# A change to a kernel

A Trainium2 kernel in raw Bass. Each change is traced through the code before it is run; then its result is given, and at the end why.

## The inputs

From the reference program:

~~~python
D_MODEL = 1024
BATCH = 1
SEQ = 1024
DEPTH = 1
DEC_BATCH = 8
DEC_SEQ = 8
PAST_LEN = 2048
PAGE_SIZE = 128
HEAD_DIM = 64
A_WIDTH = D_MODEL // 2
N_HEADS_A = A_WIDTH // HEAD_DIM
IDX_HEADS = 4
IDX_DIM = 64
IDX_SCALE = (IDX_HEADS * IDX_DIM) ** -0.5
ATT_SCALE = HEAD_DIM ** -0.5
TOPK_MAX = 256
Q_BLOCK = 128
REL_BUCKETS = 32
REL_MAX_DIST = 128
HEAD_B = 64
B_WIDTH = D_MODEL // 2
N_HEADS_B = B_WIDTH // HEAD_B
D_DECAY = 64
D_AAA = 64
D_GATE = 128
GN_EPS = 64e-5
D_FF = 4 * D_MODEL
RMS_EPS = 1e-6
RWKV_SPLIT = (B_WIDTH, D_DECAY, B_WIDTH, B_WIDTH, D_AAA, D_GATE)
RWKV_COLS = 3 * B_WIDTH + D_DECAY + D_AAA + D_GATE
RWKV_OFF = 3 * A_WIDTH + IDX_HEADS * IDX_DIM + IDX_DIM + IDX_HEADS
SPLIT_SIZES = (A_WIDTH, A_WIDTH, A_WIDTH, IDX_HEADS * IDX_DIM, IDX_DIM, IDX_HEADS, RWKV_COLS, D_MODEL, D_MODEL)
N_COLS = RWKV_OFF + RWKV_COLS + 2 * D_MODEL
kernel_name = 'hybrid_dsa_rwkv7_gated_step'
~~~

The reference program's inputs, by name, type and shape:

~~~text
x_prompt: float32 [1, 1024, 1024]
x_sample: float32 [8, 8, 1024]
cache_k: float32 [160, 128, 8, 64]
cache_v: float32 [160, 128, 8, 64]
cache_idx_k: float32 [160, 128, 64]
state_wkv: float32 [8, 8, 64, 64]
state_shift: float32 [8, 1024]
page_table: int32 [8, 16]
rel_bias: float32 [32, 8]
norm_mix: float32 [1024]
w_in: float32 [1024, 5700]
rwkv_mu: float32 [1792]
rwkv_w0: float32 [512]
rwkv_w2: float32 [64, 512]
rwkv_a0: float32 [512]
rwkv_a2: float32 [64, 512]
rwkv_g2: float32 [128, 512]
rwkv_k_k: float32 [512]
rwkv_k_a: float32 [512]
rwkv_r_k: float32 [8, 64]
rwkv_ln_w: float32 [512]
rwkv_ln_b: float32 [512]
w_branch_a: float32 [512, 1024]
w_branch_b: float32 [512, 1024]
w_out: float32 [1024, 1024]
norm_mlp: float32 [1024]
w_mlp_in: float32 [1024, 4096]
w_mlp_out: float32 [4096, 1024]
norm_final: float32 [1024]
~~~

## The kernel

This version passes the check below. Parts that the changes do not touch are left out, as marked.

~~~python
import itertools
from contextlib import ExitStack
import concourse.bass as bass
import numpy as np
from concourse import mybir
F32 = mybir.dt.float32
BF16 = mybir.dt.bfloat16
I32 = mybir.dt.int32
ALU = mybir.AluOpType
ACT = mybir.ActivationFunctionType
AX = mybir.AxisListType
ds = bass.ds
D = 1024
KO = D // 128
TP = 1024
NB, ST = 8, 8
TS = NB * ST
NT = TP + TS
NTX = NT + NB
PAST, PAGE = 2048, 128
NPG = PAST // PAGE
HA, DH = 8, 64
HP = HA // 2
# ... lines 24 to 28 left out
W_RW = 1860
W_R, W_WD, W_RK, W_RV, W_AD, W_GD = (W_RW + o for o in (0, 512, 576, 1088, 1600, 1664))
W_GA, W_GB = 3652, 4676
B_QI, B_KI, B_R, B_RK, B_RV, B_LO, B_GD, B_Q, B_K, B_V, NBLK = 0, 2, 3, 7, 11, 15, 16, 17, 21, 25, 29
# ... lines 33 to 43 left out
    def sb(self, name, shape, dt=F32, stack=None):
        return (stack or self.stack).enter_context(self.nc.sbuf_tensor(self._name(name), shape, dt))
    def ps(self, name, shape, stack):
        return stack.enter_context(self.nc.psum_tensor(self._name(name), shape, F32))
    def sem(self, name):
        self.sems.append(self.counts.enter_context(self.nc.semaphore(self._name(name))))
        return self.sems[-1]
# ... lines 51 to 56 left out
                def _(sp):
                    for s in self.sems:
                        sp.sem_clear(s)
    def dram(self, name, shape, dt=F32):
        return self.nc.dram_tensor(name, shape, dt, kind="Internal").ap()
class Chain:
    def __init__(self, eng, sem):
        self.eng, self.sem, self.n, self.seen = eng, sem, 0, 0
    def mark(self, ins):
        self.n += 1
        ins.then_inc(self.sem, 1)
# ... lines 68 to 71 left out
    def done(self, ins):
        self.mark(ins)
        self.wait()
# ... lines 75 to 86 left out
        def _(pool):
            nc.gpsimd.memset(p.ident[:, :], 0.0).then_inc(s, 1)
            nc.gpsimd.memset(p.halves[:, :], 0.0).then_inc(s, 1)
            nc.gpsimd.memset(p.ones[:, :], 1.0).then_inc(s, 1)
            pool.wait_ge(s, 3)
            nc.gpsimd.affine_select(out=p.ident[:, :], in_=p.ident[:, :], compare_op=ALU.not_equal, fill=1.0,
                                    base=0, pattern=[[-1, 128]], channel_multiplier=1).then_inc(s, 1)
            pool.wait_ge(s, 4)
            nc.gpsimd.memset(p.halves[0:64, 0:64], 1.0).then_inc(s, 1)
            pool.wait_ge(s, 5)
            nc.gpsimd.memset(p.halves[64:128, 64:128], 1.0).then_inc(s, 1)
            pool.wait_ge(s, 6)
def settle(p, eng, name):
    eng.sem_inc(p.settled[name])
def load_x(nc, p, x_prompt, x_sample, state_shift):
# ... lines 102 to 105 left out
    turned, kept = p.sem("x_turned"), p.sem("xT_kept")
# ... lines 107 to 109 left out
    xs = x_sample.rearrange("b t d -> (b t) d")
    with own, nc.Block() as block:
# ... lines 112 to 147 left out
        def evacuate(eng, copy, half):
            def one(n, b, rows):
                eng.wait_ge(turned, n + 1)
                src = ps[:, b, half, :].rearrange("p (k t) -> p k t", k=4)[:, :, 0:rows]
# ... lines 152 to 157 left out
        def _(act):
            evacuate(act, nc.scalar.copy, 0)
        @block.vector
        def _(dve):
            evacuate(dve, nc.vector.tensor_copy, 1)
def norm_t(nc, p, x, gain, out=None):
# ... lines 164 to 170 left out
    g_in, squared, summed, rooted, chain = (p.sem(n) for n in ("gain_in", "squared", "summed", "rooted", "norm_chain"))
    with own, nc.Block() as block:
        @block.sync
        def _(sp):
            with nc.allow_non_contiguous_dma(reason="one gain per channel"):
                sp.dma_start(g[:, :], gain.rearrange("(k p) -> p k", p=128)).then_inc(g_in, 16)
        @block.gpsimd
        def _(pool):
            nc.gpsimd.memset(eps[:, :], 1e-6).then_inc(g_in, 1)
# ... lines 180 to 194 left out
        def _(pe):
            n = 0
            for c, (t0, w) in enumerate(CH):
                for k in range(KO):
                    pe.wait_ge(squared, n + 1)
                    nc.tensor.matmul(ps[:, c, 0:w], p.ones[:, :], sq[:, n % 4, 0:w], start=(k == 0),
                                     stop=(k == KO - 1)).then_inc(summed, 1)
                    n += 1
        @block.vector
        def _(dve):
            chain_ = Chain(dve, chain)
            dve.wait_ge(g_in, 17)
            for c, (t0, w) in enumerate(CH):
                dve.wait_ge(rooted, c + 1)
                chain_.done(nc.vector.reciprocal(rs[:, c, 0:w], rs[:, c, 0:w]))
                for k in range(KO):
                    chain_.mark(nc.vector.scalar_tensor_tensor(
                        out=out[:, k, t0:t0 + w], in0=x[:, k, t0:t0 + w], scalar=g[:, k:k + 1],
                        in1=rs[:, c, 0:w], op0=ALU.mult, op1=ALU.mult))
            chain_.wait()
NI = TP // 128
SEARCHED = [i for i in range(NI) if (i + 1) * 128 > TOPK]
S_OFF = {i: sum((j + 1) * 128 for j in SEARCHED if j < i) for i in SEARCHED}
S_ALL = sum((i + 1) * 128 for i in SEARCHED)
M_OFF = [sum((j + 1) * 128 for j in range(i)) for i in range(NI + 1)]
NKS = PAST + TS
def causal_masks(nc, p, stack):
# ... lines 222 to 224 left out
    with nc.Block() as block:
        @block.gpsimd
        def _(pool):
# ... lines 228 to 233 left out
            nc.gpsimd.affine_select(out=v, in_=v, compare_op=ALU.is_ge, fill=NEG, base=0,
                                    pattern=[[-ST, NB], [-1, ST]], channel_multiplier=1).then_inc(s, 1)
            pool.wait_ge(s, 4)
            nc.gpsimd.affine_select(out=v, in_=v, compare_op=ALU.is_ge, fill=NEG, base=ST - 1,
# ... lines 238 to 244 stand in the diff
    SLOTS, RING = 4, 4
    w = sb("w_pr", [128, SLOTS, KO * 128])
    stage = sb("stage_pr", [128, 2, NTX])
    qi, kw = sb("qi", [128, 2, NTX]), sb("kw", [68, NTX])
    ki = sb("ki", [128, NT])
    rel = sb("relu_dots", [128, RING, 512])
    pt = sb("page_ids", [1, NB * NPG], I32)
    pages = sb("idx_pages", [128, NB, NPG * 64])
    kt = sb("idx_keys_T", [128, 2, TP])
    qw = sb("qi_and_weights", [128, 2 * IH, TS])
# ... lines 255 to 278 stand in the diff
    page_in = [[p.sem(f"ps_page_in{b}_{by}") for by in ("sp", "act")] for b in range(NB)]
# ... lines 280 to 288 stand in the diff
    NU = len(units)
    tiles = [(j, 128, p.sc[:, S_OFF[i]:S_OFF[i] + (i + 1) * 128]) for j, i in enumerate(SEARCHED)]
# ... lines 291 to 297 stand in the diff
            .then_inc(page_in[b][by], 16)
    with own, nc.Block() as block:
        @block.sync
        def _(sp):
            def weights():
                for n, (parts, _, _) in enumerate(blocks):
# ... lines 304 to 306 left out
                    for c0, src in parts:
                        dst = w[:, n % SLOTS, :].rearrange("p (k c) -> p k c", k=KO)[:, :, c0:c0 + src.shape[1]]
                        sp.dma_start(dst, src.rearrange("(k p) c -> p k c", p=128)).then_inc(w_ready[n % SLOTS], 16)
            def key_pages():
# ... lines 311 to 317 stand in the diff
                sp.dma_start(pt[:, :], page_table.rearrange("b (o g) -> o (b g)", o=1)).then_inc(S["pt_in"], 16)
# ... lines 319 to 324 stand in the diff
                sp.dma_start(shift_sample, last[1:1 + NB, :]).then_inc(S["last_out"], 16)
                yield 18.0
                sp.wait_ge(S["kw_stored"], 16)
                for e in range(2):
                    sp.dma_start(ki[64 * e:64 * e + 64, :], p.proj[B_KI, 0:64, 0:NT]).then_inc(S["ki_in"], 16)
# ... lines 330 to 335 left out
                sp.dma_start(p.bias_d.rearrange("h p m -> p h m"), eb[:, :, :]).then_inc(S["nb_kept"], 16)
                yield NEW + 1.0
                sp.wait_ge(S["q_stored"], 32)
                for h in range(IH):
                    for e in range(2):
                        src = p.proj[B_QI + h // 2, 64 * (h % 2):64 * (h % 2) + 64, TP:NT]
# ... lines 342 to 347 stand in the diff
            sp.wait_ge(S["s_mask"], 1)
            for h in range(2):
                sp.dma_start(p.msk_d[:, h * ST:h * ST + ST, :], msk[:, :]).then_inc(S["m_kept"], 16)
            sp.wait_ge(S["m_kept"], 32)
            sp.wait_ge(S["h_kept"], 16)
# ... lines 353 to 358 stand in the diff
            def project():
                loads = [0] * SLOTS
                for n, (parts, width, _) in enumerate(blocks):
                    loads[n % SLOTS] += len(parts)
                    wk = w[:, n % SLOTS, :].rearrange("p (k c) -> p k c", k=KO)
                    for c, (t0, m) in enumerate(CHX):
                        q = 3 * n + c
                        for half in range(2):
# ... lines 367 to 369 left out
                            if half == 0 and q >= 2:
                                pe.wait_ge(S["kept"], q - 1)
# ... lines 372 to 416 left out
            def turn_pages(b, half):
# ... lines 418 to 422 left out
                else:
                    pe.wait_ge(S["kt_made"], 2 * b + half - 1)
# ... lines 425 to 428 left out
            def dots_past(b):
                s = b % 2
                pe.wait_ge(S["kt_made"], 2 * b + 2)
                pe.wait_ge(S["staged"], b + 1)
                if b >= 2:
                    pe.wait_ge(S["weighed"], 2 * b - 2)
                for g in range(NPG):
                    r0 = 64 * (g % 2)
                    o = s * 256 + (g // 2) * 32
                    ins = MM(B[:, 2 + g % 2, o:o + 32], kt[r0:r0 + 64, s, (g // 2) * 128:(g // 2) * 128 + 128],
# ... lines 439 to 452 stand in the diff
                        pe.wait_ge(S["scores_kept"], q - 1)
# ... lines 454 to 457 left out
            weave(project(), bias(), turn_last(), turn_kw(), dots_new(), past())
        @block.scalar
# ... lines 460 to 466 stand in the diff
                        act.wait_ge(S["made"], q + 1)
                        if n == 0:
# ... lines 469 to 479 stand in the diff
            def keep_last():
                yield 10.5
                act.wait_ge(S["last_turned"], 1)
                nc.scalar.copy(last[:, :], B[0:1 + NB, 2:4, :].rearrange("p a c -> p (a c)")).then_inc(S["last_kept"], 1)
            def key_pages():
                yield 0.0
                act.wait_ge(S["pt_in"], 16)
                for n, (b, g) in enumerate((b, g) for b in range(NB) for g in BY_ACT):
                    yield 1.2 * n
                    load_page(act, b, g, 1)
            def relu():
# ... lines 491 to 496 stand in the diff
                    nc.scalar.activation(rel[0:m, u % RING, 0:n], B[0:m, u % RING, 0:n], ACT.Relu).then_inc(S["relued"], 1)
# ... lines 498 to 511 stand in the diff
            ch = Chain(dve, S["chain"])
            ch.mark(V.memset(cnt[:, :], 0.0))
            ch.mark(V.memset(zeros[:, :], 0.0))
            ch.mark(V.memset(p.lo[TS:128, nj - 1:nj], 0.0))
            ch.done(V.memset(p.hi[TS:128, nj - 1:nj], 0.0))
            V.memset(eb[:, :, NE:NW], 0.0).then_inc(S["nb_sub"], 1)
# ... lines 518 to 524 left out
            for g in range(3):
# ... lines 526 to 528 left out
                src = B[0:r, g % 2, 0:a * 128].rearrange("p (a c) -> p a c", a=a)[:, :, 0:68]
                V.tensor_copy(kn[0:r, 4 * g:4 * g + a, :], src).then_inc(S["kw_rows"], 1)
# ... lines 531 to 570 left out
                V.tensor_copy(p.ss[0:TS, q * 512:q * 512 + 512], B[0:TS, 4 + q % 2, :]).then_inc(S["scores_kept"], 1)
# ... lines 572 to 597 left out
            for i in range(NI):
                if i not in SEARCHED:
# ... lines 600 to 606 stand in the diff
                ch.mark(nc.vector.scalar_tensor_tensor(out=t, in0=x, scalar=p.lo[0:m, j:j + 1], in1=a,
                                                       op0=ALU.is_gt, op1=ALU.subtract))
# ... lines 609 to 614 left out
                out = msk[:, :] if i is None else p.mask[:, M_OFF[i]:M_OFF[i + 1]]
                ins = nc.vector.tensor_scalar(out, a, 1.0, -NEG, ALU.subtract, ALU.mult)
                if i is None:
                    ins.then_inc(S["s_mask"], 1)
                else:
                    ch.done(ins)
RD = -float(np.exp(-0.5))
VECS = ("w0", "a0", "k_k", "k_a", "r_k", "ln_w", "ln_b", "mu_r", "mu_k", "mu_v")
CK = 64
NC = TP // CK
LV = 5
def rwkv_constants():
# ... lines 627 to 634 left out
    half = lambda m: np.concatenate([m[0:64, 0:64], m[0:64, 0:64]], 0)
# ... lines 636 to 651 left out
def rwkv(nc, p, a, wkv_prompt, wkv_sample, const_d):
    own = ExitStack()
    w_in = a["w_in"]
    def sb(name, shape, dt=F32):
        return p.sb(name, shape, dt, stack=own)
    _, at = rwkv_constants()
    cst = sb("rwkv_const", [128, max(e for _, e in at.values())])
    def const(n):
# ... lines 660 to 669 stand in the diff
    lw, av, c, c2 = (sb(n, [128, NT]) for n in ("log_decay", "a_rate", "cum", "cum_before"))
    e1, e2, e3 = c, c2, lw
    kk, nrm, kn = (sb(n, [128, NT]) for n in ("kk", "kk_norm", "k_new"))
    bon, y = sb("bonus", [128, NT]), dif[2]
# ... lines 674 to 704 left out
    GB, TB, AVB, WXB, EB, SB, YB = 0, 1, 2, 3, 4, 6, 7
# ... lines 706 to 708 left out
    ROUND = {
# ... lines 710 to 716 left out
        "s_kept": NC - 1, "y1_made": 2, "y1_kept": 2, "so_made": 1, "so_kept": 1,
# ... lines 718 to 724 stand in the diff
    HS = [slice(64 * h, 64 * h + 64) for h in range(2)]
    Q = [slice(32 * q, 32 * q + 32) for q in range(4)]
    CROSS = ((0, 0), (1, 1), (0, 1), (1, 0))
    def mix_parts(x, d):
        xs_, ds_ = x[:, TP:NT].rearrange("p (b t) -> p b t", b=NB), d[:, TP:NT].rearrange("p (b t) -> p b t", b=NB)
        return [(d[:, 1:TP], x[:, 0:TP - 1], x[:, 1:TP]), (ds_[:, :, 1:ST], xs_[:, :, 0:ST - 1], xs_[:, :, 1:ST]),
                (ds_[:, :, 0], x[:, NT:NTX], xs_[:, :, 0])]
    def state(c_):
        return nf[:, 0, :] if c_ == 1 else st[:, c_, :]
# ... lines 734 to 754 stand in the diff
                    sp.wait_ge(S["bon_done"], i * 3)
                    sp.wait_ge(S["turned"], i * NI)
                    sp.wait_ge(S["s_turned"], i)
                for dst, blk, n in ((raw[1], B_RK, "raw_k"), (raw[0], B_R, "raw_r"), (raw[2], B_RV, "raw_v")):
                    sp.dma_start(dst[:, :], p.proj[blk + i]).then_inc(S[n], 16)
            def load_states(i):
                if i:
                    sp.wait_ge(S["out_s"], i * 32)
                for h in range(2):
# ... lines 764 to 769 stand in the diff
                    load_raw(i + 1)
# ... lines 771 to 785 left out
        def _(pool):
            ch = Chain(pool, S["pool"])
            ch.done(nc.gpsimd.memset(eps_gn[:, :], 64e-5))
            ch.done(nc.gpsimd.memset(xw[:, :, :], 0.0))
            for i in range(HP):
                if i:
                    pool.wait_ge(S["round_made"], i)
                for x_, d, n in ((raw[0], dif[0], "raw_r"), (raw[2], dif[2], "raw_v")):
                    pool.wait_ge(S[n], i * 16 + 16)
                    for o, i0, i1 in mix_parts(x_, d):
                        nc.gpsimd.tensor_tensor(o, i0, i1, ALU.subtract).then_inc(S["pool_dif"], 1)
                    nc.gpsimd.tensor_scalar(d[:, 0:1], x_[:, 0:1], -1.0, None, ALU.mult).then_inc(S["pool_dif"], 1)
        @block.tensor
        def _(pe):
            MM = nc.tensor.matmul
            steps = iter([(n, k) for n in range(NU) for k in range(KO)])
            def gate(count):
                for n, k in itertools.islice(steps, count):
                    w = CH[n // (2 * KO)][1]
                    if k == 0:
                        pe.wait_ge(gate_w[n % 2], 16 * (n // 2) + 16)
                        if n % (2 * KO) == 0:
                            pe.wait_ge(S["h_in"], 16 * (n // (2 * KO)) + 16)
                        if n:
                            pe.wait_ge(S["gate_kept"], n)
                    ins = MM(B[:, GB, 0:w], gw[:, n % 2, k, :], hc[:, k, 0:w], start=(k == 0), stop=(k == KO - 1))
                    if k == KO - 1:
                        ins.then_inc(S["gate_made"], 1)
            def prelude(i):
# ... lines 815 to 831 left out
                gate(16)
                pe.wait_ge(S["act_sa"], i * 6 + 6)
                pe.wait_ge(S["rk_made"], i + 1)
# ... lines 835 to 841 stand in the diff
                for t in (2 * g, 2 * g + 1):
# ... lines 843 to 1041 left out
            def normalise(i):
# ... lines 1043 to 1054 left out
                for c_, (t0, w) in enumerate(CH):
# ... lines 1056 to 1065 stand in the diff
                for g in range(4):
                    products(i, g)
                for l in range(LV):
                    for L in range(2):
                        level_p(i, L, l)
                    if l < 2:
# ... lines 1072 to 1083 stand in the diff
                    last_x(i, L)
# ... lines 1085 to 1102 left out
                for step in range(4, 9):
# ... lines 1104 to 1107 left out
                    if step < 8:
                        gate(2)
                normalise(i)
# ... lines 1111 to 1120 stand in the diff
                act.dma_start(gw[:, n % 2, :, :], w_in[:, col:col + 128].rearrange("(k p) c -> p k c", p=128))\
                    .then_inc(gate_w[n % 2], 16)
            def load_h(c_):
                t0, w = CH[c_]
                act.dma_start(hc[:, :, 0:w], p.h_d[:, :, t0:t0 + w].rearrange("k p t -> p k t")).then_inc(S["h_in"], 16)
            def keep_gate(n):
                c_, m = divmod(n, 2 * KO)
                t0, w = CH[c_]
                act.wait_ge(S["gate_made"], n + 1)
# ... lines 1130 to 1133 left out
                nc.scalar.activation(gr[:, n % 2, 0:w], B[:, GB, 0:w], ACT.Sigmoid).then_inc(S["gate_kept"], 1)
# ... lines 1135 to 1138 left out
            def prelude(i):
# ... lines 1140 to 1157 left out
                keep_gate(12 * i + 1)
                act.wait_ge(S["c_ready"], i + 1)
                nc.scalar.activation(f[:, :], fa[:, :], ACT.Exp).then_inc(S["act_exp"], 1)
                nc.scalar.activation(e2[:, :], c2[:, :], ACT.Exp).then_inc(S["act_exp"], 1)
# ... lines 1162 to 1168 stand in the diff
                if t >= 4:
# ... lines 1170 to 1176 left out
            def keep_values(i, g):
                act.wait_ge(S["av_made"], i * 4 + g + 1)
                src = B[:, AVB, (g % 2) * 256:(g % 2) * 256 + 256].rearrange("p (j c) -> p j c", j=4)
                nc.scalar.copy(wa[:, g % 2, :, 0:64], src).then_inc(S["av_kept"], 1)
# ... lines 1181 to 1200 left out
            def keep_y(i, g):
                act.wait_ge(S["rp_kept"], i * 4 + g + 1)
                dst = y[:, g * 256:g * 256 + 256].rearrange("p (t e c) -> p e t c", t=2, e=2)
                src = B[:, EB:EB + 2, 384:512].rearrange("p e (t c) -> p e t c", t=2)
                nc.scalar.copy(dst, src).then_inc(S["y0_kept"], 1)
# ... lines 1206 to 1209 left out
            for i in range(HP):
# ... lines 1211 to 1220 stand in the diff
                    assemble(i, L)
# ... lines 1222 to 1242 left out
                nc.scalar.copy(y[:, TP:NT], B[:, 5, 0:TS]).then_inc(S["s_yk"], 1)
# ... lines 1244 to 1256 left out
            keep_gate(NU - 1)
            for b in range(2):
                act.wait_ge(gate_out[b], 16 * (NU // 2))
        @block.vector
# ... lines 1261 to 1267 stand in the diff
                ch.done(V.tensor_scalar(d[:, 0:1], x[:, 0:1], -1.0, None, ALU.mult))
                return V.scalar_tensor_tensor(out=x[:, 0:NT], in0=d[:, :], scalar=mu, in1=x[:, 0:NT], op0=ALU.mult,
                                              op1=ALU.add)
            def prelude(i):
# ... lines 1272 to 1276 left out
                ch.mark(V.scalar_tensor_tensor(out=r, in0=dif[0][:, :], scalar=vs[:, 7:8], in1=r, op0=ALU.mult,
                                               op1=ALU.add))
                ch.mark(V.scalar_tensor_tensor(out=v, in0=dif[2][:, :], scalar=vs[:, 9:10], in1=v, op0=ALU.mult,
# ... lines 1280 to 1285 stand in the diff
                ch.done(V.tensor_tensor(cp, cp, mm[:, :].rearrange("p (t o) -> p t o", o=1)
                                        .to_broadcast([128, NC, CK]), ALU.subtract))
                ch.mark(V.tensor_tensor(fa[:, 0:NC - 1], cp[:, 0:NC - 1, CK - 1], mm[:, 1:NC], ALU.add))
                ch.mark(V.tensor_copy(fa[:, NC - 1:NC], c[:, TP - 1:TP]))
                ch.mark(V.tensor_copy(fa[:, NC:NC + NB], c[:, TP + ST - 1:NT:ST]))
                ch.done(V.tensor_tensor(c2[:, :], c[:, :], lw[:, :], ALU.subtract))
                dve.sem_inc(S["c_ready"])
# ... lines 1293 to 1377 left out
            def sample(i, step):
# ... lines 1379 to 1427 left out
                elif step == 7:
# ... lines 1429 to 1435 left out
                    V.tensor_tensor(y[:, TP:NT], y[:, TP:NT], B[:, 4, 0:TS], ALU.add).then_inc(S["s_ya"], 1)
            def normalise(i):
# ... lines 1438 to 1450 left out
                for c_, (t0, w) in enumerate(CH):
# ... lines 1452 to 1464 stand in the diff
                    keep_products(i, g)
# ... lines 1466 to 1488 left out
BUCKETS, MAX_DIST = 32, 128
NE, NW = 383, 384
SCALE = DH ** -0.5
def bucket_one_hot():
# ... lines 1493 to 1496 left out
    one = (np.arange(BUCKETS)[:, None] == b[None, :]).astype(np.float32)
    return np.ascontiguousarray(one[:, ::-1])
def weave(*streams):
    ahead = [[next(s), n, s] for n, s in enumerate(streams)]
    while ahead:
        first = min(ahead)
        try:
            first[0] = next(first[2])
        except StopIteration:
            ahead.remove(first)
# ... lines 1507 to 1509 left out
def attention(nc, p, k_prompt, v_prompt, k_sample, v_sample, cache_k, cache_v, page_table):
    own = ExitStack()
    def sb(name, shape, dt=F32):
        return p.sb(name, shape, dt, stack=own)
# ... lines 1514 to 1537 left out
    T = p.ps("turn_ps", [128, 512], own)
# ... lines 1539 to 1542 left out
    OS, BK = M[:, 0:128], M[:, 128:256]
# ... lines 1544 to 1547 left out
    number = {t: n for n, t in enumerate(turns)}
# ... lines 1549 to 1554 left out
    S = {n: p.sem("at_" + n) for n in names}
    k_in = [p.sem(f"at_k_in{j}") for j in range(2)]
    v_in = [p.sem(f"at_v_in{j}") for j in range(NQ)]
    HS = [slice(64 * h, 64 * h + 64) for h in range(2)]
# ... lines 1559 to 1870 left out
            def keep_keys():
                for J in range(NB * NQ):
                    b, j = divmod(J, NQ)
                    for c in (1, 3):
                        yield b + 0.2 * j + 0.05 * c + 0.001
                        act.wait_ge(S["k_turned"], J * HP + c + 1)
                        if J >= 2:
                            act.wait_ge(S["scored"], J - 1)
                        nc.scalar.copy(ktb[:, J % 2, c, :], KT[:, 1, :]).then_inc(S["kt_act"], 1)
# ... lines 1880 to 1940 left out
                V.tensor_scalar(ng[:, s:s + 1], mx[:, h, 0:1], last, -1.0, ALU.max, ALU.mult).then_inc(S["kept"], 1)
# ... lines 1942 to 1973 left out
            def keep_keys():
                for J in range(NB * NQ):
                    b, j = divmod(J, NQ)
                    for c in (0, 2):
                        yield b + 0.2 * j + 0.05 * c + 0.001
                        dve.wait_ge(S["k_turned"], J * HP + c + 1)
                        if J >= 2:
                            dve.wait_ge(S["scored"], J - 1)
                        V.tensor_copy(ktb[:, J % 2, c, :], KT[:, 0, :]).then_inc(S["kt_dve"], 1)
# ... lines 1983 to 2041 left out
                        V.tensor_copy(p.att_t[HS[h], :, TP + b * ST:TP + b * ST + ST], src).then_inc(S["done"], 1)
# ... lines 2043 to 2045 left out
class Halves:
    SLOTS, SUMS = 3, 2
# ... lines 2048 to 2057 left out
        self.w_in = [p.sem(f"w_in_{tag}{s}") for s in range(self.SLOTS)]
        self.made, self.by_act, self.by_dve = (p.sem(f"{n}_{tag}") for n in ("made", "kept_act", "kept_dve"))
        self.summed = p.sem("summed_" + tag)
        self.chain = p.sem("chain_" + tag)
# ... lines 2062 to 2066 left out
        keep = self.kinds[u] == "keep"
# ... lines 2068 to 2084 left out
        V = self.nc.vector
# ... lines 2086 to 2091 left out
    def multiply(self, pe, u, right, before=None):
# ... lines 2093 to 2119 left out
        top, low = rows
# ... lines 2121 to 2138 left out
def merge_and_mlp(nc, p, x1, w_a, w_b, w_out, gain, w_1, w_2):
    own = ExitStack()
    H2, R, LO, HI = KO // 2, FF // D, slice(0, 544), slice(544, 1088)
    A, BR, OUT, ML = 0, H2, 2 * H2, 3 * H2
# ... lines 2143 to 2148 left out
    rw_t, gate = hm[:, 0:HP, :], hm[:, HP:KO, :]
# ... lines 2150 to 2165 left out
    gate_in = [p.sem(f"mm_gate_in{n}") for n in range(2)]
    with own, nc.Block() as block:
# ... lines 2168 to 2197 left out
        def _(pool):
            nc.gpsimd.memset(eps[:, :], 1e-6).then_inc(eps_set, 1)
            nc.gpsimd.memset(rs[:, :], 0.0).then_inc(eps_set, 1)
# ... lines 2201 to 2277 left out
        def _(dve):
# ... lines 2279 to 2331 left out
            for j in range(H2):
                u, top, low = OUT + j, hm[:, j, :], hm[:, j + H2, :]
# ... lines 2334 to 2353 left out
            for r in range(R):
                for j in range(H2):
                    u = ML + r * KO + j
                    top, low = rows = (hid[:, j, :], hid[:, j + H2, :])
# ... lines 2358 to 2385 left out
def norm_rows_out(nc, p, x, gain, y_prompt, y_sample):
# ... lines 2387 to 2393 left out
    gain_in, eps_set, turned, squared, rooted, chain, kept = (
# ... lines 2395 to 2400 left out
    with own, nc.Block() as block:
        @block.gpsimd
        def _(pool):
            nc.gpsimd.memset(eps[:, :], 1e-6).then_inc(eps_set, 1)
        @block.tensor
        def _(pe):
            for n in range(N):
                if n >= 4:
                    pe.wait_ge(kept, n - 3)
                for k in range(KO):
                    ins = nc.tensor.transpose(ps[0:W[n], n % 4, k * 128:k * 128 + 128],
                                              x[:, k, n * 128:n * 128 + W[n]], p.ident[:, :])
                ins.then_inc(turned, 1)
# ... lines 2414 to 2428 left out
        def _(dve):
            ch = Chain(dve, chain)
            dve.wait_ge(gain_in, 16)
            for n in range(N):
                dve.wait_ge(rooted, n + 1)
                ch.done(nc.vector.reciprocal(rv[0:W[n], n:n + 1], rt[0:W[n], n:n + 1]))
                if n >= 4:
                    dve.wait_ge(out[n % 4], 16 * (n // 4))
                nc.vector.scalar_tensor_tensor(out=rows[0:W[n], n % 4, :], in0=ps[0:W[n], n % 4, :],
                                               scalar=rv[0:W[n], n:n + 1], in1=gain_rows[0:W[n], :], op0=ALU.mult,
                                               op1=ALU.mult).then_inc(kept, 1)
        @block.sync
        def _(sp):
            sp.dma_start(gain_rows[:, :], bass.AP(gain.tensor, 0, [[0, 128], [1, D]])).then_inc(gain_in, 16)
            for n in range(N):
                sp.wait_ge(kept, n + 1)
                dst = yp[n * 128:n * 128 + 128, :] if n < NI else ys
                sp.dma_start(dst, rows[0:W[n], n % 4, :]).then_inc(out[n % 4], 16)
            for s in range(4):
                sp.wait_ge(out[s], 16 * len(range(s, N, 4)))
def hybrid_step(nc, a, o, const_d, one_hot):
    stack = ExitStack()
    p = Prog(nc, stack)
    p.proj = p.dram("proj_T", (NBLK, 128, NTX))
# ... lines 2453 to 2457 left out
    p.msk_d = p.dram("mask_of_sample", (NB, 2 * ST, NKS), BF16)
# ... lines 2459 to 2464 stand in the diff
            p.sc = p.sb("scores", [128, S_ALL], stack=first)
            p.ss = p.sb("scores_sample", [TS, NKS], stack=first)
            p.lo = p.sb("lower_end", [128, len(SEARCHED) + 1], stack=first)
            p.hi = p.sb("upper_end", [128, len(SEARCHED) + 1], stack=first)
            p.stage(causal_masks, first)
# ... lines 2470 to 2476 stand in the diff
            p.near = p.sb("near", [128, HA, 256], stack=seen)
            p.near_k = p.sb("near_of_sample", [128, 128 + ST], stack=seen)
            p.stage(attention, o["k_prompt"], o["v_prompt"], o["k_sample"], o["v_sample"], a["cache_k"], a["cache_v"],
                    a["page_table"])
# ... lines 2481 to 2511 left out
~~~

## The check

Each version is built for the chip and then run in the instruction-level simulator with its race detector on. The run must end, and the outputs must be finite and agree with the reference within bounds. A version can fail by a data race, a semaphore race, a deadlock, NaN or inf, wrong values, a read of memory that it has not written, or a refusal by the build. The simulator fills memory that was never written with NaN and refuses most reads of bytes that still belong to an earlier tile. The race detector takes semaphore waits and drains, with what follows from them, as order. Queue order serves between TensorE's matmuls and transposes, except in the row-tile case below; on another engine it does not order a compute instruction's write after an earlier compute instruction's read, whatever the distance. It also counts as data races, when nothing orders them, two engines on one PSUM bank and 32-partition quadrant, reads included; two matmuls from different row tiles of one tiling mode into one bank and quadrant; and two Pool instructions in which different Q7 cores both read or both write the same 16 partitions, the cores being counted from each operand's start partition. A wait on an engine's compute instruction covers its earlier compute instructions. Most reads of SBUF or PSUM bytes last written under another tensor's name are refused, padding included.

## Change 1, to the kernel above

~~~diff
--- before.py
+++ after.py
@@ -238,7 +238,7 @@
                                     pattern=[[ST, NB], [0, ST]], channel_multiplier=-1).then_inc(s, 1)
             pool.wait_ge(s, 5)
 def project_score_select(nc, p, w_in, rel_bias, one_hot, idxk_prompt, idxk_sample, cache_idx_k, page_table, shift_prompt,
-                         shift_sample):
+                         shift_sample, a):
     own = ExitStack()
     def sb(name, shape, dt=F32):
         return p.sb(name, shape, dt, stack=own)
@@ -255,24 +255,25 @@
     qws = sb("qi_and_weights_of_batch", [128, 2, 2 * IH * ST])
     wd = sb("weighed_dots", [128, 2, NPG * IH * ST])
     sct = sb("scores_T", [128, NPG, TS])
-    last = sb("last_rows", [1 + NB, D])
+    last = rel.rearrange("p a c -> p (a c)")[0:1 + NB, 0:D]
+    low, gd, mul = sb("lora_in", [128, NTX]), sb("gate_in", [128, NTX]), sb("mu_lora", [128, 2])
     nj = len(SEARCHED) + 1
     mid, cnt = sb("mid", [128, nj]), sb("count", [128, nj])
     up, down = sb("is_lower_end", [128, nj], I32), sb("is_upper_end", [128, nj], I32)
-    above = sb("above", [128, NKS])
     flat = pages.rearrange("p b c -> p (b c)")
-    ties, rank = flat[:, 0:NKS], flat[:, NKS:2 * NKS]
+    above, ties, rank = (flat[:, n * NKS:n * NKS + NKS] for n in range(3))
     zeros = sb("zeros", [128, 1])
     msk = sb("sample_mask", [TS, NKS], BF16)
     oh, rb = sb("one_hot", [BUCKETS, NE]), sb("rel_bias_sb", [BUCKETS, HA])
     rbb = sb("rel_bias_wide", [BUCKETS, HA, 128])
     eb = sb("bias_by_distance", [128, HA, NW])
+    dif = eb.rearrange("p h m -> p (h m)")[:, 0:NT]
     B = p.ps("first_banks", [128, 8, 512], own)
     kn = p.kw_rows
     names = ("made", "kept", "kw_stored", "q_stored", "ki_in", "qw_in", "pt_in", "last_turned", "last_kept", "last_out",
              "h_kept", "nb_in", "nb_wide", "nb_made", "nb_sub", "nb_kept", "kw_turned", "kw_rows", "idxk_out", "dotted",
              "relued", "added", "pages_turned", "kt_made", "staged", "past_dotted", "weighed", "summed", "backed",
-             "scores_kept", "chain", "s_mask", "m_kept")
+             "scores_kept", "chain", "s_mask", "m_kept", "vec_in", "pool", "mixed", "bent", "lora_kept")
     S = {n: p.sem("ps_" + n) for n in names}
     w_ready = [p.sem(f"ps_w_in{s}") for s in range(SLOTS)]
     stored = [p.sem(f"ps_stored{s}") for s in range(2)]
@@ -280,9 +281,9 @@
     def col(c, n=128):
         return [(0, w_in[:, c:c + n])]
     blocks = [(col(W_KI, 68), 68, B_KI)] + [(col(W_QI + 128 * j), 128, B_QI + j) for j in range(2)]
+    blocks += [([(0, w_in[:, W_WD:W_WD + 64]), (64, w_in[:, W_AD:W_AD + 64])], 128, B_LO), (col(W_GD), 128, B_GD)]
     for c, b in ((W_R, B_R), (W_RK, B_RK), (W_RV, B_RV), (W_Q, B_Q), (W_K, B_K), (W_V, B_V)):
         blocks += [(col(c + 128 * j), 128, b + j) for j in range(4)]
-    blocks += [(col(W_GD), 128, B_GD), ([(0, w_in[:, W_WD:W_WD + 64]), (64, w_in[:, W_AD:W_AD + 64])], 128, B_LO)]
     NBK = len(blocks)
     units = [(i, h, c, min(512, (i + 1) * 128 - c)) for i in SEARCHED for h in range(IH)
              for c in range(0, (i + 1) * 128, 512)] + [(NI, h, 0, TS) for h in range(IH)]
@@ -291,7 +292,7 @@
     tiles.append((nj - 1, TS, p.ss[0:TS, :]))
     BY_ACT = [g for g in range(NPG) if g % 3 == 2]
     BY_SP = [g for g in range(NPG) if g % 3 != 2]
-    CHUNK, NEW, ITEM, PASTS, BATCH = 4.9, 46.0, 0.75, 84.0, 5.0
+    CHUNK, NEW, ITEM, PASTS, BATCH = 4.9, 46.0, 0.5, 68.0, 1.3
     def load_page(eng, b, g, by):
         page = eng.value_load(pt[0:1, b * NPG + g:b * NPG + g + 1], min_val=0, max_val=cache_idx_k.shape[0] - 1)
         eng.dma_start(pages[:, b, g * 64:g * 64 + 64], cache_idx_k[ds(page, 1), :, :].rearrange("a p d -> (a p) d"))\
@@ -311,7 +312,7 @@
                 yield 0.0
                 sp.wait_ge(S["pt_in"], 16)
                 for n, (b, g) in enumerate((b, g) for b in range(NB) for g in BY_SP):
-                    yield 1.1 * n
+                    yield 0.7 * n
                     load_page(sp, b, g, 0)
             def once():
                 yield -2.0
@@ -319,6 +320,11 @@
                 yield -0.5
                 sp.dma_start(oh[:, :], one_hot).then_inc(S["nb_in"], 16)
                 sp.dma_start(rb[:, :], rel_bias).then_inc(S["nb_in"], 16)
+                mu = a["rwkv_mu"]
+                with nc.allow_non_contiguous_dma(reason="one number per channel"):
+                    sp.dma_start(mul[0:64, 0:1], mu[512:576].rearrange("(p o) -> p o", o=1)).then_inc(S["vec_in"], 16)
+                    sp.dma_start(mul[64:128, 0:1], mu[1600:1664].rearrange("(p o) -> p o", o=1)).then_inc(S["vec_in"], 16)
+                    sp.dma_start(mul[:, 1:2], mu[1664:1792].rearrange("(p o) -> p o", o=1)).then_inc(S["vec_in"], 16)
                 yield 12.0
                 sp.wait_ge(S["last_kept"], 1)
                 sp.dma_start(shift_prompt, last[0:1, :]).then_inc(S["last_out"], 16)
@@ -342,6 +348,13 @@
                         sp.dma_start(qw[64 * e:64 * e + 64, h, :], src).then_inc(S["qw_in"], 16)
                     src = p.proj[B_KI, 64 + h:65 + h, TP:NT].to_broadcast([128, TS])
                     sp.dma_start(qw[:, IH + h, :], src).then_inc(S["qw_in"], 16)
+                yield PASTS + 1.0
+                mu = a["rwkv_mu"]
+                with nc.allow_non_contiguous_dma(reason="one number per channel"):
+                    for n, src in enumerate((a["rwkv_w0"], a["rwkv_a0"], a["rwkv_k_k"], a["rwkv_k_a"],
+                                             a["rwkv_r_k"].rearrange("h d -> (h d)"), a["rwkv_ln_w"], a["rwkv_ln_b"],
+                                             mu[0:512], mu[576:1088], mu[1088:1600])):
+                        sp.dma_start(p.vec[:, :, n], src.rearrange("(c p) -> p c", p=128)).then_inc(S["vec_in"], 16)
                 yield PASTS + NB * BATCH + 20.0
                 sp.dma_start(p.h_d.rearrange("k p t -> p k t"), p.hT[:, :, 0:NT]).then_inc(S["h_kept"], 16)
             weave(once(), weights(), key_pages())
@@ -353,6 +366,24 @@
             sp.wait_ge(S["nb_kept"], 16)
             sp.wait_ge(S["idxk_out"], 32)
             sp.wait_ge(S["last_out"], 32)
+        @block.gpsimd
+        def _(pool):
+            G = nc.gpsimd
+            ch = Chain(pool, S["pool"])
+            pool.wait_ge(S["vec_in"], 16 * 3)
+            pool.wait_ge(S["nb_kept"], 16)
+            for n, x in enumerate((low, gd)):
+                pool.wait_ge(S["kept"], 3 * (4 + n))
+                xs, ds_ = (t[:, TP:NT].rearrange("p (b t) -> p b t", b=NB) for t in (x, dif))
+                ch.mark(G.tensor_tensor(dif[:, 1:TP], x[:, 0:TP - 1], x[:, 1:TP], ALU.subtract))
+                ch.mark(G.tensor_tensor(ds_[:, :, 1:ST], xs[:, :, 0:ST - 1], xs[:, :, 1:ST], ALU.subtract))
+                ch.mark(G.tensor_tensor(ds_[:, :, 0], x[:, NT:NTX], xs[:, :, 0], ALU.subtract))
+                ch.done(G.tensor_scalar(dif[:, 0:1], x[:, 0:1], -1.0, None, ALU.mult))
+                ch.done(G.tensor_scalar(dif[:, :], dif[:, :], mul[:, n:n + 1], None, ALU.mult))
+                G.tensor_tensor(x[:, 0:NT], x[:, 0:NT], dif[:, :], ALU.add).then_inc(S["mixed"], 1)
+                pool.wait_ge(S["mixed"], n + 1)
+            pool.wait_ge(S["vec_in"], 16 * 13)
+            ch.done(G.tensor_scalar(p.vec[:, :, 10], p.vec[:, :, 3], -1.0, 1.0, ALU.mult, ALU.add))
         @block.tensor
         def _(pe):
             MM = nc.tensor.matmul
@@ -439,14 +470,15 @@
                              qws[r0:r0 + 64, s, 0:32], start=True, stop=True)
                 ins.then_inc(S["past_dotted"], 1)
             def past():
-                for b in range(NB):
-                    for half in range(2):
-                        yield PASTS + BATCH * b + 1.2 * half
+                for b in range(NB + 1):
+                    for half in range(2 if b < NB else 0):
+                        yield PASTS + BATCH * b + 0.2 * half
                         turn_pages(b, half)
-                    yield PASTS + BATCH * b + 3.0
-                    dots_past(b)
+                    if b:
+                        yield PASTS + BATCH * b + 0.6
+                        dots_past(b - 1)
                 for q in range(NPG // 4):
-                    yield PASTS + BATCH * NB + 4.0 + 2.0 * q
+                    yield PASTS + BATCH * NB + 2.0 + 0.5 * q
                     if q == 0:
                         pe.wait_ge(S["summed"], 2 * NB)
                     if q >= 2:
@@ -460,7 +492,7 @@
         def _(act):
             def keep():
                 for n, (_, width, blk) in enumerate(blocks):
-                    m_ = n - 3
+                    m_ = n - 5
                     for c, (t0, m) in enumerate(CHX):
                         q = 3 * n + c
                         yield CHUNK * (q + 1) + 0.05
@@ -469,11 +501,15 @@
                             dst = kw[:, :]
                         elif n < 3:
                             dst = qi[:, n - 1, :]
+                        elif n < 5:
+                            dst = (low, gd)[n - 3][:, :]
                         else:
                             dst = stage[:, m_ % 2, :]
                             if c == 0 and m_ >= 2:
                                 act.wait_ge(stored[m_ % 2], 16 * (m_ // 2))
                         nc.scalar.copy(dst[:, t0:t0 + m], B[0:width, 6 + q % 2, 0:m]).then_inc(S["kept"], 1)
+                    if n in (3, 4):
+                        continue
                     act.wait_ge(S["kept"], 3 * n + 3)
                     sem = S["kw_stored"] if n == 0 else S["q_stored"] if n < 3 else stored[m_ % 2]
                     act.dma_start(p.proj[blk, 0:width, :], dst).then_inc(sem, 16)
@@ -491,6 +527,8 @@
                 for u, (i, h, c, n) in enumerate(units):
                     yield NEW + ITEM * u + 0.3
                     act.wait_ge(S["dotted"], u + 1)
+                    if u == 0:
+                        act.wait_ge(S["last_out"], 32)
                     if u >= RING:
                         act.wait_ge(S["added"], u - RING + 1)
                     m = 128 if i < NI else TS
@@ -498,14 +536,22 @@
             def keep_keys():
                 for b in range(NB):
                     for half in range(2):
-                        yield PASTS + BATCH * b + 1.2 * half + 0.6
+                        yield PASTS + BATCH * b + 0.2 * half + 0.1
                         act.wait_ge(S["pages_turned"], 2 * b + half + 1)
                         if b >= 2:
                             act.wait_ge(S["past_dotted"], b - 1)
                         nc.scalar.copy(kt[:, b % 2, half * 512:half * 512 + 512], B[:, half, :]).then_inc(S["kt_made"], 1)
-            weave(keep(), keep_last(), key_pages(), relu(), keep_keys())
+            def bend():
+                for n, (x, func) in enumerate(((low[0:64, 0:NT], ACT.Tanh), (gd[:, 0:NT], ACT.Sigmoid))):
+                    yield PASTS + NB * BATCH + 30.0 + 10.0 * n
+                    act.wait_ge(S["mixed"], n + 1)
+                    nc.scalar.activation(x, x, func).then_inc(S["bent"], 1)
+                    act.wait_ge(S["bent"], n + 1)
+                    act.dma_start(p.proj[(B_LO, B_GD)[n]], (low, gd)[n][:, :]).then_inc(S["lora_kept"], 16)
+            weave(keep(), keep_last(), key_pages(), relu(), keep_keys(), bend())
             for s in range(2):
-                act.wait_ge(stored[s], 16 * ((NBK - 3) // 2))
+                act.wait_ge(stored[s], 16 * ((NBK - 5) // 2))
+            act.wait_ge(S["lora_kept"], 32)
         @block.vector
         def _(dve):
             V = nc.vector
@@ -600,7 +646,7 @@
                     if i:
                         ch.mark(nc.vector.memset(p.mask[:, M_OFF[i]:M_OFF[i] + i * 128], 0.0))
                     ch.mark(nc.vector.tensor_copy(p.mask[:, M_OFF[i] + i * 128:M_OFF[i + 1]], p.neg_p[:, :]))
-            for j, m, x in tiles:
+            for j, m, x in tiles[-1:] + tiles[:-1]:
                 n = x.shape[1]
                 a, t, r, c = above[0:m, 0:n], ties[0:m, 0:n], rank[0:m, 0:n], cnt[0:m, j:j + 1]
                 ch.done(nc.vector.tensor_scalar(a, x, p.hi[0:m, j:j + 1], 0.0, ALU.is_gt, ALU.add, accum_out=c))
@@ -660,10 +706,9 @@
         return cst[:, at[n][0]:at[n][1]]
     low = sb("lora_in", [128, NTX])
     gd = sb("gate_in", [128, NTX])
-    mul = sb("mu_lora", [128, 2])
     w2a2 = sb("w2_a2", [128, 512])
     g2 = sb("g2", [128, 512])
-    vec = sb("vectors", [128, HP, len(VECS) + 1])
+    vec = p.vec
     raw = [sb(f"raw_{n}", [128, NTX]) for n in "rkv"]
     dif = [sb(f"prev_minus_{n}", [128, NT]) for n in "rkv"]
     r, k, v = (x[:, 0:NT] for x in raw)
@@ -718,7 +763,7 @@
         "s_turned": 1, "s_rows": 1, "s_am": 1, "s_ak": 1, "s_pm": 2, "s_pk": 2, "s_xm": 2, "s_xk": 2,
         "ss_turned": 1, "ss_kept": 1, "s_gm": 1, "s_gk": 1, "s_um": 1, "s_uk": 1, "s_uvm": 1, "s_sm": 1, "s_ym": 1,
         "s_yk": 1, "s_ya": 1, "s_sk": 1, "s_ot": 1, "s_ok": 2}
-    S = {n: p.sem("rw_" + n) for n in (*ROUND, "once_in", "lora_act", "lora_dve", "pool", "dve", "h_in", "gate_made",
+    S = {n: p.sem("rw_" + n) for n in (*ROUND, "once_in", "lora_in", "pool", "dve", "h_in", "gate_made",
                                        "gate_kept")}
     gate_w = [p.sem(f"rw_gate_w{b}") for b in range(2)]
     gate_out = [p.sem(f"rw_gate_out{b}") for b in range(2)]
@@ -734,21 +779,9 @@
     with own, nc.Block() as block:
         @block.sync
         def _(sp):
-            sp.dma_start(cst[:, :], const_d).then_inc(S["once_in"], 16)
-            sp.dma_start(low[:, :], p.proj[B_LO]).then_inc(S["once_in"], 16)
-            sp.dma_start(gd[:, :], p.proj[B_GD]).then_inc(S["once_in"], 16)
-            sp.dma_start(w2a2[0:64, :], a["rwkv_w2"]).then_inc(S["once_in"], 16)
-            sp.dma_start(w2a2[64:128, :], a["rwkv_a2"]).then_inc(S["once_in"], 16)
-            sp.dma_start(g2[:, :], a["rwkv_g2"]).then_inc(S["once_in"], 16)
-            mu = a["rwkv_mu"]
-            with nc.allow_non_contiguous_dma(reason="one number per channel"):
-                for n, src in enumerate((a["rwkv_w0"], a["rwkv_a0"], a["rwkv_k_k"], a["rwkv_k_a"],
-                                         a["rwkv_r_k"].rearrange("h d -> (h d)"), a["rwkv_ln_w"], a["rwkv_ln_b"],
-                                         mu[0:512], mu[576:1088], mu[1088:1600])):
-                    sp.dma_start(vec[:, :, n], src.rearrange("(c p) -> p c", p=128)).then_inc(S["once_in"], 16)
-                sp.dma_start(mul[0:64, 0:1], mu[512:576].rearrange("(p o) -> p o", o=1)).then_inc(S["once_in"], 16)
-                sp.dma_start(mul[64:128, 0:1], mu[1600:1664].rearrange("(p o) -> p o", o=1)).then_inc(S["once_in"], 16)
-                sp.dma_start(mul[:, 1:2], mu[1664:1792].rearrange("(p o) -> p o", o=1)).then_inc(S["once_in"], 16)
+            sp.dma_start(low[:, :], p.proj[B_LO]).then_inc(S["lora_in"], 16)
+            sp.dma_start(w2a2[0:64, :], a["rwkv_w2"]).then_inc(S["lora_in"], 16)
+            sp.dma_start(w2a2[64:128, :], a["rwkv_a2"]).then_inc(S["lora_in"], 16)
             def load_raw(i):
                 if i:
                     sp.wait_ge(S["tilde"], i)
@@ -764,6 +797,9 @@
                     src = a["state_wkv"][:, 2 * i + h, :, :].rearrange("b v k -> v b k")
                     sp.dma_start(sn[:, :, h * 64:h * 64 + 64], src).then_inc(S["state_in"], 16)
             load_raw(0)
+            sp.dma_start(cst[:, :], const_d).then_inc(S["once_in"], 16)
+            sp.dma_start(gd[:, :], p.proj[B_GD]).then_inc(S["once_in"], 16)
+            sp.dma_start(g2[:, :], a["rwkv_g2"]).then_inc(S["once_in"], 16)
             load_states(0)
             for i in range(HP):
                 if i + 1 < HP:
@@ -835,7 +871,7 @@
                 for c_, (t0, w) in enumerate(CH):
                     MM(B[:, HI + c_, 0:w], p.halves[:, :], bon[:, t0:t0 + w], start=True, stop=True)\
                         .then_inc(S["pe_bon"], 1)
-                gate(24)
+                gate(16)
             def products(i, g):
                 if g >= 2:
                     pe.wait_ge(S["a_kept"], i * 8 + 2 * (g - 2) + 2)
@@ -1056,10 +1092,11 @@
                     MM(B[:, HI + c_, 0:w], g2[:, i * 128:i * 128 + 128], gd[:, t0:t0 + w], start=True, stop=True)\
                         .then_inc(S["pe_g"], 1)
                 gate(4)
-            pe.wait_ge(S["lora_act"], 2)
-            pe.wait_ge(S["lora_dve"], 4)
+            pe.wait_ge(S["lora_in"], 16 * 3)
             for i in range(HP):
                 prelude(i)
+                if i == 0:
+                    pe.wait_ge(S["once_in"], 16 * 3)
                 pe.wait_ge(S["tilde"], i + 1)
                 pe.wait_ge(S["bon_done"], i * 3 + 3)
                 pe.wait_ge(S["act_nrm"], i * 3 + 3)
@@ -1072,12 +1109,12 @@
                         turn(i, 2 * l)
                     elif l < 4:
                         weigh_values(i, l - 2)
-                    gate(2)
+                    gate(3 if l < 4 else 2)
                     for L in range(2):
                         level_x(i, L, l)
                     if l < 2:
                         turn(i, 2 * l + 1)
-                    gate(1 if l < 4 else 2)
+                    gate(2)
                 for L in range(2):
                     last_p(i, L)
                 for L in range(2):
@@ -1111,10 +1148,6 @@
             gate(8)
         @block.scalar
         def _(act):
-            act.wait_ge(S["lora_dve"], 2)
-            nc.scalar.activation(low[0:64, 0:NT], low[0:64, 0:NT], ACT.Tanh).then_inc(S["lora_act"], 1)
-            act.wait_ge(S["lora_dve"], 4)
-            nc.scalar.activation(gd[:, 0:NT], gd[:, 0:NT], ACT.Sigmoid).then_inc(S["lora_act"], 1)
             def load_gate(n):
                 m = n % (2 * KO)
                 col = W_GA + m * 128 if m < KO else W_GB + (m - KO) * 128
@@ -1162,7 +1195,7 @@
                 nc.scalar.activation(e3[:, :], c[:, :], ACT.Exp, scale=-1.0).then_inc(S["act_exp"], 1)
                 act.wait_ge(S["act_exp"], i * 4 + 3)
                 nc.scalar.activation(e1[:, :], c[:, :], ACT.Exp).then_inc(S["act_exp"], 1)
-                for n in range(2, 6):
+                for n in range(2, 5):
                     keep_gate(12 * i + n)
             def keep_rows(i, t):
                 act.wait_ge(S["turned"], i * NI + t + 1)
@@ -1211,10 +1244,11 @@
                 prelude(i)
                 for t in range(4):
                     keep_rows(i, t)
-                keep_gate(12 * i + 6)
+                keep_gate(12 * i + 5)
                 for g in range(2):
                     keep_values(i, g)
-                keep_gate(12 * i + 7)
+                for n in range(6, 8):
+                    keep_gate(12 * i + n)
                 for L in range(2):
                     keep_last_p(i, L)
                 for L in range(2):
@@ -1261,7 +1295,6 @@
         def _(dve):
             V = nc.vector
             ch = Chain(dve, S["dve"])
-            dve.wait_ge(S["once_in"], 19 * 16)
             def mix(x, d, mu):
                 for o, i0, i1 in mix_parts(x, d):
                     ch.mark(V.tensor_tensor(o, i0, i1, ALU.subtract))
@@ -1280,6 +1313,8 @@
                                                op1=ALU.add))
                 dve.wait_ge(S["act_sa"], i * 6 + 3)
                 ch.done(V.tensor_scalar(lw[:, :], lw[:, :], RD, None, ALU.mult))
+                if i == 0:
+                    dve.wait_ge(S["once_in"], 16 * 3)
                 ch.done(V.tensor_tensor_scan(c[:, :], const("reset"), lw[:, :], 0.0, ALU.mult, ALU.add))
                 cp = c[:, 0:TP].rearrange("p (t s) -> p t s", s=CK)
                 ch.done(V.tensor_copy(mm[:, :], cp[:, :, CK // 2 - 1]))
@@ -1452,13 +1487,6 @@
                     dve.wait_ge(S["pe_g"], i * 3 + (3 if c_ == 0 else c_ + 1))
                     ins = V.tensor_tensor(kn[:, t0:t0 + w], y[:, t0:t0 + w], B[:, HI + c_, 0:w], ALU.mult)
                 ins.then_inc(S["round_made"], 1)
-            mix(low, dif[1], mul[:, 0:1]).then_inc(S["lora_dve"], 1)
-            dve.wait_ge(S["lora_dve"], 1)
-            dve.sem_inc(S["lora_dve"])
-            mix(gd, dif[1], mul[:, 1:2]).then_inc(S["lora_dve"], 1)
-            ch.done(V.tensor_scalar(vec[:, :, 10], vec[:, :, 3], -1.0, 1.0, ALU.mult, ALU.add))
-            dve.wait_ge(S["lora_dve"], 3)
-            dve.sem_inc(S["lora_dve"])
             for i in range(HP):
                 prelude(i)
                 for g in range(4):
@@ -2459,6 +2487,7 @@
     with stack:
         p.stage(constants)
         p.mask = p.sb("mask", [128, M_OFF[-1]], BF16)
+        p.vec = p.sb("vectors", [128, HP, len(VECS) + 1])
         with ExitStack() as first:
             p.hT = p.sb("hT", [128, KO, NTX], stack=first)
             p.kw_rows = p.sb("kw_rows", [128, NI + 1, 68], stack=first)
@@ -2470,7 +2499,7 @@
             p.stage(load_x, a["x_prompt"], a["x_sample"], a["state_shift"])
             p.stage(norm_t, p.hT, a["norm_mix"])
             p.stage(project_score_select, a["w_in"], a["rel_bias"], one_hot, o["idxk_prompt"], o["idxk_sample"],
-                    a["cache_idx_k"], a["page_table"], o["shift_prompt"], o["shift_sample"])
+                    a["cache_idx_k"], a["page_table"], o["shift_prompt"], o["shift_sample"], a)
         p.stage(rwkv, a, o["wkv_prompt"], o["wkv_sample"], const_d)
         p.att_t = p.sb("att_T", [128, HP, NT])
         with ExitStack() as seen:
~~~

### Trace

1. The hunks in diff order.
   - Signature: `project_score_select` gains `a`.
   - Buffers: `last` becomes a view of `rel`, `above` a view of `pages`, and `dif` a view of `eb`. `low`, `gd` and `mul` are new. Semaphores `vec_in`, `pool`, `mixed`, `bent` and `lora_kept` are new.
   - Blocks: the LO and GD blocks move to n = 3 and 4. The schedule constants change.
   - SP: three `mul` loads and ten `p.vec` loads all increment `vec_in`.
   - Pool: a new mixing program. PE: `past()` is reordered.
   - ACT: `keep()` is re-indexed, relu waits on `last_out`, and `bend()` is added.
   - DVE: the last tile is selected first.
   - `rwkv`: lora mixing is removed, `once_in` is split, and gate counts move. `hybrid_step`: `p.vec` is allocated outside.

2. Space in the changed stage. Removed per partition: `above` 2112*4 = 8448 B and `last` 4096 B. Added: `low` and `gd` at 1096*4 = 4384 B each, `mul` 8 B and `p.vec` 4*11*4 = 176 B. The total shrinks. Later stages carry 176 B for `p.vec`, which `rwkv` already had.

3. Do the views fit? `flat` holds 8*1024 = 8192 elements and three views need 6336. `eb` holds 8*384 = 3072 and `dif` needs 1088. `rel` holds 2048 and `last` needs 1024. All stay in range under their own tensor's name.

4. Can relu overwrite `last` before it is stored? `shift_prompt` and `shift_sample` each add 16. At u = 0 `act.wait_ge(S["last_out"], 32)` requires both, and they are issued near 12 in SP's order, before the relus at 46.3. This closes there.

5. Does `dif` overwrite `eb` too early? Pool first passes `pool.wait_ge(S["nb_kept"], 16)`, and the store of `eb` to `bias_d` carries that increment. The visible reader has finished.

6. Are `low` and `gd` complete when Pool reads them? Block 3 performs copies q = 9, 10, 11, so `kept` reaches 12, and Pool waits for 3*(4+0) = 12. Block 4 brings 15, and Pool waits for 15. The four `dif` writes are disjoint, and `ch.done` follows the fourth. The scaling is waited on, and the add raises `mixed`, which Pool waits for before rewriting `dif`. Every operand is in SBUF and starts at partition 0, so the Q7 core mapping is constant.

7. Who can satisfy Pool's first wait on `vec_in`? SP issues `mul[0:64, 0:1]`, `mul[64:128, 0:1]` and `mul[:, 1:2]`, each `.then_inc(S["vec_in"], 16)`. Pool has `pool.wait_ge(S["vec_in"], 16 * 3)`. Under `yield PASTS + 1.0`, SP issues ten more loads into `p.vec[:, :, n]`, all with `.then_inc(S["vec_in"], 16)`. The total is 208.

8. Is there an order between the first three completions and the later ten? The printed waits between them in `once()` are `last_kept`, `kw_stored` and `q_stored`, and none depends on `vec_in`. The key, weight and bias paths depend on PE, ACT and DVE, not on Pool. Pool's `mixed` goes to `bend()`, and ACT does not feed it back to SP before the ten loads. The `yield` numbers only order code emission.
   If nothing else orders them, a schedule may hold `mul[:, 1:2]` in flight while a `p.vec` load supplies the third 16. The wait for 48 would then pass with one `mul` load unfinished. The Trainium skill's DMA page says that completion is not FIFO per issuing engine, and that two DMAs in flight sharing one semaphore can satisfy a wait with the wrong increments. The final wait for 208 is sound, because it is the total. The wait for 48 is not a total: unless the ten increments are ordered after the first three or after the wait, different increments can meet it. Some intermediate lines are left out, so an SP wait on this path there cannot be excluded, but no printed line supplies one.

9. `bend()`: `mixed` 1 precedes Tanh on `low[0:64]`, and `mixed` 2 precedes Sigmoid on `gd`. Each is waited on through `bent` before its DMA. ACT waits for `lora_kept` 32 at the end, and both stores are included. The stored blocks number 29 - 5 = 24, twelve per parity, which matches `(NBK - 5) // 2`.

10. `past()`: at b = 0 only the turns are issued. At b = 1 the turns of batch 1 precede `dots_past(0)`, and at b = 8 only `dots_past(7)` remains. `turn_pages` for batch 1 waits for `kt_made` 1 and 2, which need only turned halves of batch 0. For batch 2, ACT needs `past_dotted` 1, already emitted in trip 1. No cycle appears.

11. The tile order: the sample tile now comes first. Its last instruction reads `a = above[0:64, 0:2112]` and writes `msk`, then runs `ins.then_inc(S["s_mask"], 1)` with no `ch.done`. The next trip starts with `ch.done(nc.vector.tensor_scalar(a, ...))`, writing `above[0:128, 0:n]`. Does a wait separate them? The wait inside `done` comes after that write is issued, and the lines from `ins` to the loop's end and from its head to this write are all printed. DVE never waits for `s_mask` there. VectorE queue order does not order this write after the read under the stated check. This is a second fault, a data race over the shared columns. Formerly the sample tile was last and had no successor.

12. `rwkv` loads: `lora_in` gets three increments and is waited on at 48. `once_in` also gets three and is waited on at 48. Both waits use totals. `p.vec` is complete because Pool waited for all 208 in the earlier block. Other readers of `cst` stand in lines left out.

13. Gate counts: before, 16 + 24 and then 4*3 + 4 gives 56. Now 16 + 16 and then 4*5 + 4 also gives 56. If eight steps precede the visible ones, the prelude ends at 40, matching ACT keeping units up to 4. Unit 5 completes at l = 1 after 48 steps. PE starts unit 6 only after `turn(i, 3)`, and ACT needs just rows 0 to 3 before `keep_gate(12 * i + 5)`. Units 6 and 7 end at 56 and 64, after the first two weighings. No deadlock is visible.

14. Ranking: step 11 breaks the ordering rules, and step 8 does too if no left-out line orders its loads. The `vec_in` increments occur near the start of the past-key work, well before DVE reaches tile selection. The semaphore race should be met first. If the detector regarded completions on one DMA queue as ordered, the DVE race on `above` would be reported instead. The forecast is failure, with the shared `vec_in` as the first fault.

Verdict before the run: it fails with a semaphore race (chance of passing: 4 in 100).

### Result

The version failed with a data race.

~~~text
RaceCondition: Single-core race (core 0)
WRITE(idx_pages) without proper synchronization with prior op READ(idx_pages) which is DVE instruction #566, but this WRITE is only synchronized with DVE instructions through #565.
Prior Instruction I-4431 : DVE TensorScalarPtr wait:S[ps_chain]>=9 out=[dt.bfloat16@sample_mask_set:[[2112, 64], [1, 2112]]] in=[dt.float32@idx_pages_set:[[8192, 64], [1, 2112]], 1, 1000000000000000000000000000000] op0=AluOpType.subtract reverse0=False op1=AluOpType.mult reverse1=False apply_transpose=False is_tensor_scalar_addr=False is_scalar_tensor_tensor=False is_tensor_tensor_scan=False negate_second_output=False  update:S[ps_s_mask]++1
Current Instruction I-4432 : DVE TensorScalarPtr out=[dt.float32@idx_pages_set:[[8192, 128], [1, 384]], dt.float32@count_set:[[7, 128], [1, 1]]] in=[dt.float32@scores_set:[[4224, 128], [1, 384]], dt.float32@upper_end_set:[[7, 128], [1, 1]], 0] op0=AluOpType.is_gt reverse0=False op1=AluOpType.add reverse1=False apply_transpose=False is_tensor_scalar_addr=False is_scalar_tensor_tensor=False is_tensor_tensor_scan=False negate_second_output=False  update:S[ps_chain]++1
~~~

## Trying a fix

Step 11 names this fault: I-4431, DVE #566, reads idx_pages over 2112 columns while I-4432 writes 384 of them, ordered only through #565. A wait on s_mask supplies the order. Step 8's count on vec_in, unreported, gets an explicit wait for 48.

~~~diff
--- before.py
+++ after.py
@@ -350,4 +350,5 @@
                     sp.dma_start(qw[:, IH + h, :], src).then_inc(S["qw_in"], 16)
                 yield PASTS + 1.0
+                sp.wait_ge(S["vec_in"], 16 * 3)
                 mu = a["rwkv_mu"]
                 with nc.allow_non_contiguous_dma(reason="one number per channel"):
@@ -663,4 +664,5 @@
                 if i is None:
                     ins.then_inc(S["s_mask"], 1)
+                    dve.wait_ge(S["s_mask"], 1)
                 else:
                     ch.done(ins)
~~~

The wait on s_mask puts the sample tile's last read before every later write of above. SP's wait for 48 orders the ten p.vec loads after the three mul loads, and their total of 208 stays. Neither wait can deadlock, since its increments are issued before it. No space or other count changes. The remaining risk is a fault hidden in the later tiles or in the reworked gate counts of rwkv, parts of which are left out. Chance of passing: 86 in 100.

The patched version passed the check.

The run confirms that the patched version passes the check; it was not run on a chip. The wait on `s_mask` cures the reported fault and gives up only the overlap of the mask write with the next tile's first comparison. SP's wait for 48 only makes explicit that the ten `p.vec` loads come after the three `mul` loads have landed. Its need is not proven. The new tile order stays.

## Why change 1 failed

The deciding rule is in the check's text: on an engine other than TensorE, queue order does not order a compute instruction's write after an earlier compute instruction's read, whatever the distance. Before the change the sample tile came last, so no later trip rewrote `above`, and the prompt tiles end in `ch.done(ins)`.

Whether a chip would be harmed is unclear (not run). The Trainium skill's VectorE page describes a flush between operations, but says that an instruction which is not held starts earlier. The stale data that it measures come from a read after a write, which is another hazard.

The trace in hindsight. Step 14 went wrong in its ranking. It put `pool.wait_ge(S["vec_in"], 16 * 3)` first because it comes earlier in the run.

Step 8 did not show that a late completion could let a `p.vec` load supply the third 16: it left open an SP wait in the lines left out. Step 11's pair is adjacent on one queue with no wait between, so it is unordered on every schedule. The ranking took it for granted that step 8's count was a fault.

The failing run reported step 11's pair and not `vec_in`. That does not clear the shared count for a chip: the Trainium skill's DMA page warns against in-flight DMAs sharing a semaphore, and in the failing version no printed SP wait on `vec_in` separates the three loads from the ten. In the patched version the ten increments are ordered after the three that Pool's wait counts, which makes that wait safe.

To carry over. When a loop's trips are reordered, check whether the trip that used to be last skips the completion wait that the others have, and whether any trip that now follows rewrites its scratch. Rank such an unordered pair, whose lines are all printed, above a suspected race that lines left out may order.
